# A change to a kernel

A Trainium2 kernel in raw Bass. Each change is traced through the code before it is run; then its result is given, and at the end why.

## The inputs

From the reference program:

~~~python
D_MODEL = 1024
BATCH = 1
SEQ = 256
DEPTH = 2
D_MIX = D_MODEL
HEAD_DIM = 64
A_HEADS = 6
A_DIM = A_HEADS * HEAD_DIM
IDX_HEADS = 4
IDX_DIM = 64
TOPK_MAX = 256
Q_BLOCK = 128
B_HEADS = 6
B_DK = 64
B_DV = 64
B_DIM = B_HEADS * B_DV
HGRN_CHUNK = 64
C_GROUPS = 4
C_DIM = D_MIX - A_DIM - B_DIM
C_GROUP_DIM = C_DIM // C_GROUPS
C_CHUNK = 128
ROPE_THETA = 10000.0
F_DENSE = 2816
N_EXPERTS = 8
TOP_K = 2
F_EXPERT = 3584
N_DENSE = (DEPTH + 1) // 2
N_MOE = DEPTH // 2
EPS = 1e-6
IN_WIDTHS = (A_DIM, HEAD_DIM, HEAD_DIM, IDX_HEADS * IDX_DIM, IDX_DIM, IDX_HEADS, B_HEADS * B_DK, B_HEADS * B_DK, B_HEADS * B_DV, B_HEADS * B_DV, 2 * C_DIM)
IN_DIM = sum(IN_WIDTHS)
N_HEADS = 16
HEAD_DIM_2 = D_MODEL // N_HEADS
HD = N_HEADS * HEAD_DIM_2
ROT_DIM = HEAD_DIM_2 // 4
ROPE_THETA_2 = 500000.0
N_KV_GROUPS = 2
HEADS_PER_GROUP = N_HEADS // N_KV_GROUPS
CMP_LEN = 32
CMP_STRIDE = 16
CMP_HIDDEN = 256
SLC_LEN = 64
SLC_TOPK = 16
WIN = 512
D_FF = 2816
CONV_W = 3
RMS_EPS = 1e-6
def setup_inputs(seed=0):
    out = dict(first_inputs(seed))
    for name, value in second_inputs(seed + 1).items():
        if name != "x":
            out[name + "_2"] = value
    return out
def setup_inputs(seed=0):
    import zlib
    import numpy as np
    out = dict(_drawn_inputs(seed))
    spreads = {}
    factors = {'hgrn_out_norm': 5.776,
     'gmlp_vnorm_g': 6.969,
     'gmlp_vnorm_b': 5.397,
     'gmlp_b_s': 8.0,
     'a_norm_2': 4.771,
     'a_b_f_2': 2.905,
     'a_q_gain_2': 8.0,
     'a_k_gain_2': 7.431,
     'kv_norm_2': 8.0,
     'kc_pe_2': 8.0,
     'vc_pe_2': 62.87,
     'kc_gain_2': 22.422,
     'ks_gain_2': 8.0,
     'kw_gain_2': 8.0,
     'b_norm_2': 8.0,
     'b_b_gate_2': 47.689,
     'b_q_gain_2': 8.0,
     'f_norm_2': 2.732,
     'f_conv_b_2': 5.722}
    for name, (base, spread) in spreads.items():
        noise = np.random.default_rng([zlib.crc32(name.encode()), seed]).standard_normal(out[name].shape)
        drawn = base * np.exp(spread * noise) if base else spread * noise
        out[name] = __import__('jax').numpy.asarray(drawn.astype(out[name].dtype))
    for name, factor in factors.items():
        out[name] = (out[name] * factor).astype(out[name].dtype)
    return out
~~~

## The kernel

This version passes the check below. Parts that the changes do not touch are left out, as marked.

~~~python
from contextlib import ExitStack, contextmanager
import numpy as np
import concourse.bass as bass
from concourse import mybir
F32 = mybir.dt.float32
F32R = mybir.dt.float32r
I32 = mybir.dt.int32
U32 = mybir.dt.uint32
ALU = mybir.AluOpType
ACT = mybir.ActivationFunctionType
AX = mybir.AxisListType
P = 128
D = 1024
# ... lines 14 to 82 left out
class Attention:
    def __init__(self, parts, count, lead=0):
        self.lead = lead
        self.parts, self.nth, self.first, self.last, self._at = [], [], [], [], []
        n = 0
        for kind, nh, W, turn in parts:
            self.parts.append((kind, nh, W))
            self.nth.append(n)
            self.first.append(turn in ("first", "only"))
# ... lines 92 to 121 left out
        before = (dict(self.waited), dict(self.signalled))
# ... lines 123 to 131 left out
def build(nc, a, consts, out):
    with ExitStack() as ctx:
# ... lines 134 to 162 left out
        vec_rows = semaphore("vec_rows")
        vec_wide = semaphore("vec_wide")
        vec_made = semaphore("vec_made")
# ... lines 166 to 226 left out
        rows_ready = semaphore("rows_ready")
# ... lines 228 to 284 left out
        with nc.sbuf_tensor("Z", [P, TB * FA_DIM], F32) as Zf:
# ... lines 286 to 296 left out
        ps = ctx.enter_context(nc.psum_tensor("ps", [P, 8, 512], F32))
# ... lines 298 to 302 left out
        H = Zf[:, 2048:4096].rearrange("p (b n) -> p b n", b=TB)
# ... lines 304 to 351 left out
        mod = ar(3 * D, m=3)
# ... lines 353 to 429 left out
        def pairs_of(bank):
            return ps[:, bank:bank + 2, :].rearrange("p k n -> p (k n)")[:, 0:768]
# ... lines 432 to 438 left out
        both = [("heads", 4, 66, None)] * 2
# ... lines 440 to 446 left out
        six = [(kind, 4, W, turn) for b in range(TB) for kind, W, turn in
               (("few", N_CMP, "first"), ("full", (b + 1) * P, None), ("full", (b + 1) * P, "last"))]
        nsa = Attention(one + one + six + one + six + one + six + six, count, lead=1)
        def columns_of(first, pairs, b):
            return [x[:, first:first + pairs, b * P:(b + 1) * P] for x in (xT_hi, xT_lo)]
# ... lines 452 to 488 left out
        def linears():
# ... lines 490 to 495 left out
            s["fa_in"] = linear_slots(a["a_w_in_2"][0], FA_DIM)
            s["fa_in"] = s["fa_in"][-1:] + s["fa_in"][:-1]
            s["fa_out"] = linear_slots(a["a_w_out_2"][0], D)
            s["kv"] = linear_slots(a["kv_w_2"], KV_DIM)
            for n in "kv":
                w = a[f"{n}c_w1_2"]
                s[f"{n}c"] = [(8, 256, rows(w, 0, 8, 0, 256)), (8, 256, rows(w, 8, 8, 0, 256))]
            s["nsa_in"] = linear_slots(a["b_w_in_2"][0], NSA_DIM)
            s["nsa_out"] = linear_slots(a["b_w_out_2"][0], D)
# ... lines 505 to 511 stand in the diff
        GROUPS = [(e, g) for e in range(N_EXPERTS) for g in range(E_GROUPS)]
        LAST = len(GROUPS) - 1
        def first_slot(i):
            return max(0, 6 * i - 2)
        def gate_slot(g):
            return max(0, 3 * g - 1)
        LEN, BASE = [], {}
        for name in ORDER:
            BASE[name] = len(LEN)
            if name in SL:
                LEN += [nk * nf for nk, nf, _ in SL[name]]
            elif name in ("over", "moe"):
                LEN += [SLOT] * MOE_SLOTS
            else:
                LEN += [SLOT] * (3 * N_GROUPS)
        ROUTED = BASE["over"]
# ... lines 528 to 535 stand in the diff
        def _(sp):
            counts = Counts(sp)
            got, sent = counts.got, counts.sent
            n = 0
            def load(src, nk, nf):
                nonlocal n
                r = n % RAW
                if n >= RAW:
                    sp.wait_ge(w_used, n - RAW + 1)
                dst = raw[:, r, 0:nk * nf].rearrange("p (k f) -> p k f", k=nk)
                sp.dma_start(dst, src).then_inc(raw_full[r], 16)
                n += 1
            def dense(wg, wu, wd):
                def down(g):
                    load(rows(wd, 2 * g, 2, 0, D), 2, D)
                for g in range(N_GROUPS):
                    load(rows(wg, 0, KC, g * DG, DG), KC, DG)
                    load(rows(wu, 0, KC, g * DG, DG), KC, DG)
                    if g:
                        down(g - 1)
                down(N_GROUPS - 1)
            def experts(first, last):
                wg, wu, wd = a["moe_w_gate"][0], a["moe_w_up"][0], a["moe_w_down"][0]
                at = 0
                def part(src, nk, nf):
                    nonlocal at
                    if first <= at < last:
                        load(src, nk, nf)
# ... lines 564 to 574 left out
            for name in ORDER:
                if name in SL:
                    for nk, nf, src in SL[name]:
                        load(src, nk, nf)
                elif name == "ffn0":
                    dense(a["ffn_w_gate"][0], a["ffn_w_up"][0], a["ffn_w_down"][0])
# ... lines 581 to 595 left out
                else:
                    l = int(name[-1])
                    w = a["f_w_up_2"][l]
                    dense(w[:, 0:F_DENSE], w[:, F_DENSE:2 * F_DENSE], a["f_w_down_2"][l])
# ... lines 600 to 604 left out
        def _(pool):
            counts = Counts(pool)
            got, sent = counts.got, counts.sent
            def load(dst, src, sem, **how):
                pool.dma_start(dst, src, **how).then_inc(sem, 16)
# ... lines 610 to 623 left out
            load(posi[:, 0:2], a["positions"][0].rearrange("(b p) -> p b", p=P), ld_first,
                 allow_slow_non_contiguous=True)
            load(posi[:, 2:4], a["positions_2"][0].rearrange("(b p) -> p b", p=P), ld_late,
                 allow_slow_non_contiguous=True)
            ends = a["positions_2"][0].rearrange("(n s) -> n s", s=16)[1:1 + N_CMP, 15:16]
            load(posi[0:N_CMP, 4:5], ends, ld_late, allow_slow_non_contiguous=True)
            load(router, a["moe_w_router"][0].rearrange("(c p) e -> p c e", p=P), ld_first)
            def gain_row(src):
                pool.wait_ge(gain_free, got(gain_free))
# ... lines 633 to 638 stand in the diff
                    gain_row(a["g_norm_mix"][l])
                    pool.wait_ge(lp_free, got(lp_free))
                load(onorm, a["hgrn_out_norm"][l].partition_broadcast(P), ld_lp)
                load(vn_g, a["gmlp_vnorm_g"][l].partition_broadcast(P), ld_lp)
                load(vn_b, a["gmlp_vnorm_b"][l].partition_broadcast(P), ld_lp)
                if l:
# ... lines 645 to 661 stand in the diff
                load(dst, a[name][0].partition_broadcast(P), ld_lp)
            for dst, name in ((ksg, "ks_gain_2"), (kwg, "kw_gain_2"), (kcg, "kc_gain_2")):
                load(dst, a[name].partition_broadcast(P), ld_lp)
            load(bgate, a["b_b_gate_2"][0].partition_broadcast(P), ld_lp)
            load(nqg, a["b_q_gain_2"][0].partition_broadcast(P), ld_lp)
            gain_row(a["a_norm_2"][0])
            def conv_params(l):
                pool.wait_ge(conv_free, got(conv_free))
                load(conv_rows[0:44, 0:3, :], a["f_conv_w_2"][l].rearrange("j (t p) -> t j p", p=P), ld_conv)
# ... lines 671 to 682 left out
        def _(act):
# ... lines 684 to 748 left out
            def to_columns(first=0, bank=0):
                for k in range(first // 2, 4):
                    c = max(first, 2 * k)
                    act.wait_ge(tr_psum, got(tr_psum))
                    act.activation(xT_hi[:, c:2 * k + 2, :],
                                   ps[:, bank + k, :].rearrange("p (k t) -> p k t", k=2)[:, c - 2 * k:2, :],
                                   ACT.Copy).then_inc(xT_hi_ready, 1)
            def square_sums(src):
                for b in range(TB):
                    act.wait_ge(x_ready, got(x_ready))
                    act.activation(H[:, b, :], src[:, b, :], ACT.Square, accum_out=sumsq[:, b:b + 1]).then_inc(sumsq_ready, 1)
# ... lines 760 to 763 left out
            def norm(bank=0):
                square_sums(X)
                root(rstd)
                to_columns(bank=bank)
# ... lines 768 to 810 left out
            def copy_heads(dst, banks, rows_):
                act.wait_ge(heads_tr, got(heads_tr))
                for k, (bank, w) in enumerate(banks):
                    act.activation(dst[0:rows_, 512 * k:512 * k + w], ps[0:rows_, bank, 0:w], ACT.Copy).then_inc(heads_sb, 1)
            def dense(name, conv):
                for g in range(N_GROUPS):
                    k = BASE[name] + gate_slot(g)
                    upto(k + 1 + HI - 1)
                    h = g % 2 * 512
                    if conv:
                        act.wait_ge(conv_done, got(conv_done))
                        gate = cgate[:, h:h + 512]
                    else:
                        act.wait_ge(w_used, k + 1)
                        gate = ps[:, g % 2 * 2, :]
# ... lines 826 to 831 stand in the diff
                        act.wait_ge(w_used, BASE[name] + gate_slot(g - 1) + 3)
                    act.wait_ge(act_prod, got(act_prod))
                    act.activation(aT_hi[:, h // T:h // T + 2, :], act_f[:, h:h + 512].rearrange("p (j t) -> p j t", j=2),
                                   ACT.Copy).then_inc(act_hi, 1)
                upto(BASE[name] + 3 * N_GROUPS - 1 + HI - 1)
            def rotary_sines():
                act.wait_ge(angles_ready, got(angles_ready))
                act.activation(sin1[:, :, :], sin1[:, :, :], ACT.Sin).then_inc(sines, 1)
                act.activation(cos1[:, :, :], cos1[:, :, :], ACT.Sin).then_inc(sines, 1)
# ... lines 841 to 848 left out
            def vec_row(i):
                act.wait_ge(w_used, vec_used(i))
                act.wait_ge(ld_bias[i % 2], 16 * (i // 2 + 1))
                for s in range(2):
                    last = act.activation(vec[64 * s:64 * s + 32, i % 2, :], ps[64 * s:64 * s + 32, VEC_BANK[i], :], ACT.Copy)
                last.then_inc(vec_rows, 1)
            def vec_over_rows(i):
                act.wait_ge(vec_wide, i + 1)
                w = WIDE_BANK[i]
                v = int(VECTORS[i][4]) % 3
                act.activation(mod[:, v, :].rearrange("p (k n) -> p k n", k=2), ps[:, w:w + 2, :],
                               ACT.Copy).then_inc(vec_made, 1)
            def conditioned(l):
                if l == 0:
                    act.wait_ge(vec_clear, 1)
# ... lines 864 to 870 stand in the diff
                act.wait_ge(lf_abs, got(lf_abs))
                act.activation(t, t, ACT.Exp, scale=-1.0).then_inc(lf_exp, 1)
                act.wait_ge(lf_exp, sent(lf_exp))
                act.activation(t, t, ACT.Ln, bias=ones[:, 0:1]).then_inc(lf_ln, 1)
            for l in range(2):
                conditioned(l)
                z = zrows(IN_DIM)
                base = BASE[f"in{l}"]
                upto(base + 5)
# ... lines 880 to 894 left out
                if l:
                    log_of_sigmoid(h_t1)
                copy_heads(headsT.rearrange("p n t -> p (n t)"), [(4, 512), (5, 512), (6, 512), (7, 256)], P)
                act.wait_ge(w_used, base + len(SL[f"in{l}"]))
                act.wait_ge(lin_evac, 6 + 8 * l)
                act.activation(z[:, :, BG:BG + BD], z[:, :, BG:BG + BD], ACT.Silu).then_inc(gate_silu, 1)
                act.activation(z[:, :, CU:CU + 2 * C_DIM], z[:, :, CU:CU + 2 * C_DIM], ACT.Gelu).then_inc(gelu_uv, 1)
                first = 6 * l + 2
                vec_row(first)
# ... lines 904 to 911 stand in the diff
                for level in range(LEVELS + 1):
                    act.wait_ge(decay_sum, got(decay_sum))
# ... lines 914 to 919 stand in the diff
                act.activation(bsT, ps[:, 1, 0:4], ACT.Copy).then_inc(ws_sb, 1)
                root(stat_a[:, 0:12])
                vec_row(6 * l + 5)
                upto(BASE[f"out{l}"] + 1)
                to_columns(3, bank=4)
                linear(f"out{l}")
                square_sums(X)
                root(rstd)
# ... lines 928 to 936 stand in the diff
                    act.activation(H_hi[:, :, :], H[:, :, :], ACT.Copy).then_inc(rows_high, 1)
                    upto(ROUTED + EARLY_HI - 1)
                    act.wait_ge(gate_diff, got(gate_diff))
                    act.activation(ew[:, :, 1], ew[:, :, 0], ACT.Exp).then_inc(gate_exp, 1)
                    act.wait_ge(overflow_known, 1)
                    more_than_128 = act.value_load(overflow[0:1, 0:1], min_val=0, max_val=1)
                    stop[0] = BASE["moe"] + EARLY_HI
                    with act.If(more_than_128 > 0):
                        experts(overflow_pass, BASE["over"])
# ... lines 946 to 957 left out
            to_columns(bank=4)
# ... lines 959 to 971 left out
            def conv_layer(name):
# ... lines 973 to 975 left out
                dense(name, True)
# ... lines 977 to 979 left out
            to_columns(bank=4)
# ... lines 981 to 1012 left out
        def _(pe):
# ... lines 1014 to 1026 left out
            def linear(name, blocks=TB, between={}):
# ... lines 1028 to 1030 left out
                while i < len(slots):
# ... lines 1032 to 1035 left out
                    for part in range(per):
                        hi, lo = slot(nk)
                        for k in range(nk):
                            c = part * nk + k
                            columns(c)
                            for b in range(blocks):
# ... lines 1042 to 1050 left out
            def vector(i):
                out_ = ps[:, VEC_BANK[i], :]
                for q in range(KC // 2):
                    k = n[0]
                    assert k == BASE[VECTORS[i]] + q
                    pe.wait_ge(raw_full[k % RAW], 16 * (k // RAW + 1))
                    n[0] += 1
                    w = raw[:, k % RAW, :].rearrange("p (c s f) -> p c s f", c=2, s=2)
                    for c in range(2):
                        for s in range(2):
                            last = pe.matmul(out_[HD * s:HD * s + HD, :],
                                             condT[:, 2 * q + c:2 * q + c + 1].to_broadcast([P, HD]), w[:, c, s, :],
                                             start=q == 0 and c == 0, stop=q == KC // 2 - 1 and c == 1)
                    last.then_inc(w_used, 1)
            def over_rows(i):
                pe.wait_ge(vec_rows, i + 1)
                for s in range(2):
                    rows_ = slice(HD * s, HD * s + HD)
# ... lines 1069 to 1074 stand in the diff
            due = []
            def columns(c):
# ... lines 1077 to 1084 stand in the diff
                        for c in range(max(first, 2 * k), 2 * k + 2):
                            last = pe.transpose(ps[:, bank + k, (c % 2) * T + b * P:(c % 2) * T + (b + 1) * P],
                                                src[:, b, c * P:(c + 1) * P], ident)
                        if b == TB - 1:
                            last.then_inc(tr_psum, 1)
                assert not due
                due.extend(range(first // 2, 4))
            def attend(at, bufs, Ts, ops, rows_made=None):
                def transposed(i):
# ... lines 1094 to 1126 left out
                def sums(i):
# ... lines 1128 to 1134 left out
                    if at.first[i] and o >= 2:
                        pe.wait_ge(att_taken, o - 1)
                    n_v, shared = nh // 2, len(v) == 1
                    for parity in range(2):
                        out_ = ps[HD * parity:HD * parity + HD, 2 + o % 2, :]
                        for j in range(1 if shared else n_v):
                            w = n_v * P if shared else P
                            for c in range(nch):
                                x = ((c * 2 + parity) * n_v + j) * P
                                last = pe.matmul(out_[:, j * P:j * P + w], v[0 if shared else 2 * j + parity](c),
                                                 Ts[s % 2][0:kw, x:x + w], start=at.first[i] and c == 0,
# ... lines 1146 to 1160 left out
            def dense(first=None):
                def hidden(g, m):
                    hi, lo = slot(KC)
                    for j in range(2):
                        for c in range(KC):
                            columns(c)
                            last = three(ps[:, g % 2 * 2 + m, j * T:(j + 1) * T], hi[:, c, j * P:(j + 1) * P],
                                         lo[:, c, j * P:(j + 1) * P], xT_hi[:, c, :], xT_lo[:, c, :],
                                         c == 0, c == KC - 1)
                    last.then_inc(w_used, 1)
                def down(g):
                    pe.wait_ge(act_ready, got(act_ready))
                    hi, lo = slot(2)
                    for k in range(2):
                        j = g % 2 * 2 + k
                        for b in range(TB):
                            for half in range(2):
                                last = three(ps[:, 4 + 2 * b + half, :], aT_hi[:, j, b * P:(b + 1) * P],
                                             aT_lo[:, j, b * P:(b + 1) * P], hi[:, k, half * 512:(half + 1) * 512],
                                             lo[:, k, half * 512:(half + 1) * 512], g == 0 and k == 0,
                                             g == N_GROUPS - 1 and k == 1)
                    last.then_inc(w_used, 1)
                for g in range(N_GROUPS):
                    for m in range(2):
                        hidden(g, m)
                    if g == 0 and first:
                        first()
                    if g:
                        down(g - 1)
                down(N_GROUPS - 1)
            def experts(to):
                def rows_slot(e, bank, part):
                    x0 = e % 2 * P
                    hi, lo = slot(4)
                    for k in range(4):
                        c = 4 * part + k
                        last = three(ps[:, bank, :], xT_hi[:, c, x0:x0 + P], xT_lo[:, c, x0:x0 + P], hi[:, k, :],
# ... lines 1198 to 1268 left out
                    scatter(N_EXPERTS - 1, b)
                pe.wait_ge(to.taken, 2 * N_EXPERTS)
            pe.wait_ge(ld_ident, 16)
            pe.wait_ge(cond_silu, got(cond_silu))
            pe.transpose(ps[:, 7, 0:KC], cond_rows, ident[0:KC, 0:KC]).then_inc(cond_tr, 1)
            for _ in range(8):
                pe.matmul(ps[:, 6, 0:P], ident, ident, start=True, stop=True)
            for l in range(2):
                if l == 0:
# ... lines 1278 to 1285 stand in the diff
                    pe.wait_ge(heads_ready, got(heads_ready))
                    for i, col in enumerate([AQ, AQ + P, AQ + 2 * P, None, IQ, IQ + P, None]):
                        for b in range(TB):
                            x = k_twice[:, i // 4, b].rearrange("p s d -> p (s d)") if col is None else z[:, b, col:col + P]
                            last = pe.transpose(ps[:, 4 + i // 2, (i % 2) * T + b * P:(i % 2) * T + (b + 1) * P], x, ident)
                    last.then_inc(heads_tr, 1)
                linear(f"in{l}", between={4: head_columns})
                pe.wait_ge(heads_sb, got(heads_sb, 4))
                for b in range(TB):
                    W = (b + 1) * P
                    for h in range(IDX_HEADS):
                        last = pe.matmul(ps[:, 4 + 2 * b + h % 2, (h // 2) * 256:(h // 2) * 256 + W],
                                         of_head(headsT, h)[:, 4 + h // 2, b * P:(b + 1) * P],
                                         of_head(headsT, h)[:, 6, 0:W], start=True, stop=True)
                    last.then_inc(idx_scores, 1)
                pe.wait_ge(lin_evac, got(lin_evac, 0))
                first = 6 * l + 2
                vector(first)
# ... lines 1304 to 1315 stand in the diff
                     [lambda c: z[:, c, AV:AV + HD]], None)
                    for b in range(TB) for hb in range(2)])
                pe.wait_ge(rec_rows, got(rec_rows))
                u = 0
                for src, c0 in ((z, BQ), (h_kk, 0)):
                    for c in range(c0, c0 + BD, P):
                        for b in range(TB):
                            last = pe.transpose(ps[:, 5 + u // 4, (u % 4) * P:(u % 4 + 1) * P], src[:, b, c:c + P], ident)
                            u += 1
# ... lines 1325 to 1333 left out
                def products(level):
                    W = h_W[:, level % 2, :]
                    bank = 4 + 2 * (level % 2)
                    for h in range(B_HEADS):
                        w = of_head(W[:, h // 2 * T:(h // 2 + 1) * T], h)
                        if level == LEVELS:
                            last = pe.matmul(ps[:, bank + h % 2, h // 2 * P:(h // 2 + 1) * P], w[:, 0:P], w[:, P:T],
                                             start=True, stop=True)
                            continue
                        for b in range(TB):
                            u = h // 2 * TB + b
                            x = w[:, b * P:(b + 1) * P]
                            last = pe.matmul(ps[:, bank + h % 2, u * HD:(u + 1) * HD], x, halves(x, level)[1],
# ... lines 1347 to 1360 left out
                    pe.wait_ge(weighted, got(weighted, 2))
                    products(level)
                    if level + 2 <= LEVELS:
                        decays(level + 2)
                pe.wait_ge(rec_att, got(rec_att))
                for h in range(B_HEADS):
                    v = [z[:, b, BI + h * HD:BI + (h + 1) * HD] for b in range(TB)]
                    A = [h_A[:, (h % 2 * 6 + h // 2 * TB + b) * P:][:, 0:P] for b in range(TB)]
                    pe.matmul(ps[:, 6, h * HD:(h + 1) * HD], A[0], v[0], start=True, stop=True)
# ... lines 1370 to 1377 stand in the diff
                pe.wait_ge(ws_sb, got(ws_sb, 2))
                pe.wait_ge(v_normed, got(v_normed))
                for b in range(TB):
                    for g in range(C_GROUPS):
                        c = CU + C_DIM + g * HD
                        last = pe.matmul(ps[:, 2 + b, g * HD:(g + 1) * HD], wsT[:, g, :], z[:, b, c:c + HD],
                                         start=True, stop=True)
                last.then_inc(spatial, 1)
                to_columns(mix, 3, bank=4, blocks=False)
                linear(f"out{l}")
# ... lines 1388 to 1396 stand in the diff
                        for x in (xT_hi, xT_lo):
                            last = pe.matmul(ps[0:N_EXPERTS, 4, 0:T], router[:, c, :], x[:, c, :].bitcast(F32),
                                             start=c == 0 and x is xT_hi, stop=c == KC - 1 and x is xT_lo)
                    last.then_inc(router_rows, 1)
                    turns(1, 6)
                    pe.wait_ge(router_sb, got(router_sb))
                    for b in range(TB):
                        last = pe.transpose(ps[:, 5, 32 + b * N_EXPERTS:32 + (b + 1) * N_EXPERTS],
                                            logits_of[:, b * P:(b + 1) * P], ident[0:N_EXPERTS, 0:N_EXPERTS])
# ... lines 1406 to 1425 left out
            to_columns(H, bank=4)
# ... lines 1427 to 1435 left out
            def fa_rows(hb):
                return [lambda h, b, src=src: src[:, b, (4 * hb + h) * 66:(4 * hb + h + 1) * 66] for src in (qa, ka)]
# ... lines 1438 to 1447 left out
            def conv_layer(l):
# ... lines 1449 to 1454 left out
                to_columns(H, bank=4)
                dense()
            conv_layer(0)
            turns(5, 2)
            to_columns(H, bank=4)
            linear("kv")
            to_columns(H, bank=4)
# ... lines 1462 to 1532 left out
        def _(dve):
# ... lines 1534 to 1576 left out
            def to_columns(first=0, bank=0):
                for k in range(first // 2, 4):
                    c = max(first, 2 * k)
                    dve.wait_ge(xT_hi_ready, got(xT_hi_ready))
                    dve.tensor_tensor(xT_lo[:, c:2 * k + 2, :],
                                      ps[:, bank + k, :].rearrange("p (k t) -> p k t", k=2)[:, c - 2 * k:2, :],
                                      xT_hi[:, c:2 * k + 2, :].bitcast(F32), ALU.subtract).then_inc(xT_ready, 1)
# ... lines 1584 to 1597 left out
            def scale_with_gain():
                gain_loaded()
                stt(mod[:, 1, :], mod[:, 1, :], 1.0, gain, ALU.add, ALU.mult)
            def norm_rows(adaptive):
                scale = mod[:, 1, :] if adaptive else gain
                for b in range(TB):
                    last = dve.scalar_tensor_tensor(H[:, b, :], X[:, b, :], rstd[:, b:b + 1], scale, ALU.mult, ALU.mult)
                    if adaptive:
                        step(last)
                        last = dve.tensor_tensor(H[:, b, :], H[:, b, :], mod[:, 0, :], ALU.add)
                    last.then_inc(rows_ready, 1)
                    dve.wait_ge(rows_ready, sent(rows_ready))
            def norm():
# ... lines 1611 to 1613 left out
                to_columns(bank=4)
# ... lines 1615 to 1617 left out
            def into_rows(z):
                def evac(gi, bank, f, nf):
                    step(dve.tensor_copy(z[:, 0, f:f + nf], ps[:, bank, 0:nf]))
                    dve.tensor_copy(z[:, 1, f:f + nf], ps[:, bank + 1, 0:nf]).then_inc(lin_evac, 1)
                    dve.wait_ge(lin_evac, sent(lin_evac))
                return evac
            def into_residual(gate):
                def evac(gi, bank, f, nf):
                    for b in range(TB):
                        if gate:
                            tt(mix[:, b, f:f + nf], ps[:, bank + b, 0:nf], mod[:, 2, f:f + nf], ALU.mult)
                            ins = dve.tensor_tensor(X[:, b, f:f + nf], X[:, b, f:f + nf], mix[:, b, f:f + nf], ALU.add)
                        else:
                            ins = dve.tensor_tensor(X[:, b, f:f + nf], X[:, b, f:f + nf], ps[:, bank + b, 0:nf], ALU.add)
# ... lines 1632 to 1638 left out
                return evac
            def normed_for_mixers(l):
                if l == 0:
                    dve.wait_ge(ld_x, 16)
                    beat().then_inc(x_ready, 2)
                    dve.wait_ge(x_ready, sent(x_ready, 2))
                inv_rms()
                if l == 0:
                    gain_loaded()
# ... lines 1648 to 1660 stand in the diff
            def first_angles():
                dve.wait_ge(ld_const, 16)
                dve.wait_ge(ld_first, 32)
                step(dve.tensor_copy(posf[:, 0:2], posi[:, 0:2]))
                for b in range(TB):
                    angles(posf[:, b:b + 1], const[:, C_INV1:C_INV1 + 32], 32, sin1[:, b, :], cos1[:, b, :])
                beat().then_inc(angles_ready, 1)
                dve.wait_ge(angles_ready, sent(angles_ready))
            def second_angles():
# ... lines 1670 to 1753 left out
            def dense(name, conv):
                for g in range(N_GROUPS):
                    k = BASE[name] + gate_slot(g)
                    h = g % 2 * 512
                    cols = slice(h, h + 512)
                    upto(k + 2)
                    up = ps[:, g % 2 * 2 + 1, :]
                    if conv:
                        for m, dst in ((0, cgate), (1, cval)):
                            dve.wait_ge(w_used, k + m + 1)
                            for j in range(2):
                                c = m * 22 + 2 * g + j
                                w = [convT[:, t * 44 + c:t * 44 + c + 1] for t in range(4)]
                                last = taps(dst[:, h + j * T:h + (j + 1) * T],
                                            ps[:, g % 2 * 2 + m, j * T:(j + 1) * T], w)
                                if j == 0 or m == 1:
                                    step(last)
                                else:
                                    last.then_inc(conv_done, 1)
                            if m == 0:
                                upto(k + 1 + 2)
                        up = cval[:, cols]
                    else:
                        upto(k + 1 + 2)
                        dve.wait_ge(w_used, k + 2)
# ... lines 1779 to 1785 stand in the diff
                    dve.wait_ge(act_hi, got(act_hi))
                    dve.tensor_tensor(aT_lo[:, h // T:h // T + 2, :], act_f[:, cols].rearrange("p (j t) -> p j t", j=2),
                                      aT_hi[:, h // T:h // T + 2, :].bitcast(F32), ALU.subtract).then_inc(act_ready, 1)
                upto(BASE[name] + 3 * N_GROUPS - 1 + 2)
                dve.wait_ge(w_used, BASE[name] + 3 * N_GROUPS)
            def experts(to, base):
                iota = const[:, C_IOTA:C_IOTA + P]
                def product(k):
                    dve.wait_ge(w_used, k + 1)
# ... lines 1795 to 1862 left out
            def add_gated(of):
                for b in range(TB):
                    tt(acc[:, b, :].rearrange("p (k n) -> p k n", k=2), of(b),
                       mod[:, 2, :].rearrange("p (k n) -> p k n", k=2), ALU.mult)
# ... lines 1867 to 1875 left out
            for l in range(2):
# ... lines 1877 to 2031 left out
                dve.tensor_tensor(mix[:, :, 2 * BD:D], g_t, z[:, :, CU:CU + C_DIM], ALU.mult).then_inc(rows_ready, 1)
                dve.wait_ge(rows_ready, sent(rows_ready))
                beat().then_inc(lp_free, 1)
                dve.wait_ge(lp_free, sent(lp_free))
                beat().then_inc(gain_free, 1)
                dve.wait_ge(gain_free, sent(gain_free))
                upto(BASE[f"out{l}"])
                to_columns(3, bank=4)
                def shift_and_scale():
# ... lines 2041 to 2047 stand in the diff
                gain_taken()
                if l == 0:
                    upto(BASE["ffn0"])
                to_columns()
                if l == 0:
                    upto(BASE["ffn0"] + 1)
                if l == 0:
                    dense("ffn0", False)
                else:
                    stop[0] = ROUTED + EARLY_LO
                    dve.wait_ge(rows_high, 1)
                    dve.tensor_tensor(H_lo[:, :, :], H[:, :, :], H_hi[:, :, :].bitcast(F32), ALU.subtract).then_inc(rows_low, 1)
# ... lines 2060 to 2094 left out
                        ts(place, place, float(P), ALU.subtract)
                        experts(overflow_pass, BASE["over"])
                        upto(BASE["moe"] + EARLY_LO - 1)
                        ts(place, place, float(P), ALU.add)
                    added = counts.signalled[dve_step] - made
                    with dve.Else():
                        for sem, total, more in ((w_lo_ready, ROUTED + EARLY_LO - len(WHOLE), MOE_SLOTS), (dve_step, made, added)):
                            dve.wait_ge(sem, total)
                            dve.sem_inc(sem, more)
# ... lines 2104 to 2110 stand in the diff
            dve.wait_ge(ld_gain, gains[0])
            for b in range(TB):
                dve.scalar_tensor_tensor(X[:, b, :], X[:, b, :], rstd[:, b:b + 1], gain, ALU.mult,
                                         ALU.mult).then_inc(x_ready, 1)
                dve.wait_ge(x_ready, sent(x_ready))
            beat().then_inc(gain_free, 1)
            dve.wait_ge(gain_free, sent(gain_free))
            lp_loads += 128
            dve.wait_ge(ld_lp, lp_loads)
# ... lines 2120 to 2173 left out
            def conv_layer(name):
# ... lines 2175 to 2177 left out
                dense(name, True)
# ... lines 2179 to 2187 left out
            for b in range(TB):
                dve.scalar_tensor_tensor(H[:, b, :], X[:, b, :], rstd[:, b:b + 1], gain_n, ALU.mult,
                                         ALU.mult).then_inc(rows_ready, 1)
                dve.wait_ge(rows_ready, sent(rows_ready))
            linear("kv", into_rows(zk))
            to_columns(bank=4)
# ... lines 2194 to 2228 left out
            def blocks():
                dve.wait_ge(raw_sb, got(raw_sb, 4))
                for i in range(2):
                    for side in range(2):
                        part = slice(side * HD, (side + 1) * HD)
                        src = rawT[i][part, :].rearrange("p (g n l s) -> p s l g n", g=2, l=8, s=2)[:, side]
                        for half in range(2):
                            o = blk32[i][part, 8 * half:8 * half + 8, :].rearrange("p l (g n) -> p l g n", g=2)
                            w = peT[i][part, 8 * half:8 * half + 8].unsqueeze(2).unsqueeze(2)
                            tt(o, src[:, :, :, half:half + N_CMP], w.to_broadcast([HD, 8, 2, N_CMP]), ALU.add)
# ... lines 2239 to 2244 left out
            linear("nsa_in", into_rows(zn), between={0: blocks})
# ... lines 2246 to 2318 left out
~~~

## The check

Each version is built for the chip and then run in the instruction-level simulator with its race detector on. The run must end, and the outputs must be finite and agree with the reference within bounds. A version can fail by a data race, a semaphore race, a deadlock, NaN or inf, wrong values, a read of memory that it has not written, or a refusal by the build. The simulator fills memory that was never written with NaN and refuses most reads of bytes that still belong to an earlier tile.

## Change 1, to the kernel above

~~~diff
--- before.py
+++ after.py
@@ -505,7 +505,7 @@
             return s
         SL = linears()
         N_GROUPS = F_DENSE // DG
-        ORDER = ["ada01", "ada00", "in0", "ada02", "ada04", "ada03", "ada05", "out0", "ada11", "ffn0", "ada10", "in1",
+        ORDER = ["ada01", "ada00", "in0", "ada02", "ada04", "ada03", "ada05", "out0", "ada11", "ada10", "ffn0", "in1",
                  "ada12", "ada14", "ada13", "ada15", "out1", "over", "moe",
                  "fa_in", "fa_out", "conv0", "kv", "nsa_in", "kc", "vc", "nsa_out", "conv1"]
         E_GROUPS = F_EXPERT // FG
@@ -528,8 +528,8 @@
         EARLY, EARLY_HI, EARLY_LO = RAW, HI, 2
         VECTORS = [name for name in ORDER if name.startswith("ada")]
         WHOLE = [BASE[name] + i for name in VECTORS for i in range(len(SL[name]))]
-        VEC_BANK = [0, 1, 0, 1, 0, 4, 5, 0, 0, 1, 0, 4]
-        WIDE_BANK = [4, 2, 2, 2, 2, 6, 4, 2, 2, 2, 2, 6]
+        VEC_BANK = [0, 1, 0, 1, 0, 4, 5, 4, 0, 1, 0, 4]
+        WIDE_BANK = [4, 2, 2, 2, 0, 6, 4, 6, 2, 2, 0, 6]
         def vec_used(i):
             return BASE[VECTORS[i]] + len(SL[VECTORS[i]])
         @block.sync
@@ -633,6 +633,8 @@
                 load(gain, src.partition_broadcast(P), ld_gain)
             def next_bias(i):
                 pool.wait_ge(vec_wide, i - 1)
+                if i == 8:
+                    pool.wait_ge(vec_wide, 8)
                 bias_rows(i)
             for l in range(2):
                 if l:
@@ -645,17 +647,18 @@
                     pool.wait_ge(w_used, BASE["ffn0"] + 3 * N_GROUPS)
                     pool.memset(vec[:, :, :], 0.0).then_inc(vec_clear, 1)
                     pool.wait_ge(vec_clear, 2)
-                    next_bias(7)
                     pool.wait_ge(lb_free, got(lb_free))
                     load(lb_rows, a["hgrn_lb_logits"].partition_broadcast(P), ld_lb)
-                for i in range(6 * l + 2, 6 * l + 6):
+                for i in range(6 * l + 2, 6 * l + 5):
                     next_bias(i)
                 pool.wait_ge(ws_free, got(ws_free))
                 load(ws, a["gmlp_w_s"][l].rearrange("g t s -> t g s"), ld_ws)
                 load(bs_rows, a["gmlp_b_s"][l], ld_ws)
+                next_bias(6 * l + 5)
                 gain_row(a["g_norm_ffn"][l])
                 if l == 0:
                     next_bias(6)
+                    next_bias(7)
             gain_row(a["g_final"])
             pool.wait_ge(lp_free, got(lp_free))
             for dst, name in ((qg, "a_q_gain_2"), (kg, "a_k_gain_2"), (bf_b, "a_b_f_2")):
@@ -826,6 +829,7 @@
                     act.activation(act_g[:, h:h + 512], gate, ACT.Silu).then_inc(silu_done, 1)
                     if name == "ffn0" and g == 0:
                         vec_over_rows(6)
+                        vec_over_rows(7)
                     if name == "ffn0" and g == 4:
                         second_sines()
                     if g >= 2:
@@ -864,7 +868,8 @@
                     vec_row(0)
                 square_sums(X)
                 root(rstd)
-                vec_row(6 * l + 1)
+                if l == 0:
+                    vec_row(1)
                 upto(BASE[f"in{l}"])
                 to_columns(bank=4)
             def log_of_sigmoid(t):
@@ -904,8 +909,6 @@
                 vec_row(first + 1)
                 vec_over_rows(first)
                 vec_row(first + 2)
-                vec_over_rows(first + 1)
-                vec_over_rows(first + 2)
                 attend(dsa[l], att_bufs, att_T, dsa_places)
                 act.wait_ge(rec_tr, got(rec_tr))
                 act.activation(h_QK, ps[:, 5:8, :].rearrange("p k n -> p (k n)"), ACT.Copy).then_inc(rec_cols, 1)
@@ -914,6 +917,8 @@
                     if level >= 2:
                         act.wait_ge(level_prod, (LEVELS + 2) * l + level)
                     act.activation(h_W[:, level % 2, :], pairs_of(2 * (level % 2)), ACT.Exp).then_inc(decay, 1)
+                vec_over_rows(first + 1)
+                vec_over_rows(first + 2)
                 root(stat_b[:, 0:2])
                 act.wait_ge(ws_tr, got(ws_tr))
                 act.activation(wsT.rearrange("p g n -> p (g n)"), ps[:, 0, :], ACT.Copy).then_inc(ws_sb, 1)
@@ -928,9 +933,11 @@
                 vec_over_rows(6 * l + 5)
                 if l == 0:
                     upto(BASE["ffn0"])
+                if l == 0:
+                    vec_row(6)
                 to_columns()
                 if l == 0:
-                    vec_row(6)
+                    vec_row(7)
                     dense("ffn0", False)
                 else:
                     stop[0] = ROUTED + EARLY_HI
@@ -1069,6 +1076,11 @@
                     last = pe.matmul(ps[:, WIDE_BANK[i] + s, :], two_rows[rows_, :].to_broadcast([HD, P]),
                                      vec[rows_, i % 2, :], start=True, stop=True)
                 last.then_inc(vec_wide, 1)
+            def layer_1_vectors():
+                pe.wait_ge(vec_rows, 8)
+                over_rows(6)
+                pe.wait_ge(vec_made, 4)
+                over_rows(7)
             def turns(n_, bank):
                 for _ in range(n_):
                     pe.matmul(ps[:, bank, :], ident, const[:, 0:FG], start=True, stop=True)
@@ -1077,8 +1089,10 @@
                 while due and due[0] <= c // 2:
                     pe.wait_ge(xT_ready, got(xT_ready))
                     due.pop(0)
-            def to_columns(src, first=0, bank=0, blocks=True):
+            def to_columns(src, first=0, bank=0, blocks=True, beside=None):
                 for b in range(TB):
+                    if b and beside:
+                        beside()
                     if b == 0 or blocks:
                         pe.wait_ge(rows_ready, got(rows_ready))
                     for k in range(first // 2, 4):
@@ -1278,8 +1292,8 @@
                     pe.wait_ge(cond_cols, got(cond_cols))
                     vector(0)
                     over_rows(0)
-                vector(6 * l + 1)
-                over_rows(6 * l + 1)
+                    vector(1)
+                    over_rows(1)
                 to_columns(H, bank=4)
                 z = zrows(IN_DIM)
                 def head_columns():
@@ -1304,12 +1318,9 @@
                 vector(first + 1)
                 over_rows(first)
                 vector(first + 2)
-                pe.wait_ge(vec_made, 5 * l + 1)
-                over_rows(first + 1)
-                pe.wait_ge(vec_made, 5 * l + 2)
-                over_rows(first + 2)
                 pe.wait_ge(idx_taken, got(idx_taken))
-                pe.wait_ge(vec_made, 5 * l + 3)
+                pe.wait_ge(vec_made, 6 * l + 1)
+                pe.wait_ge(vec_rows, first + 3)
                 attend(dsa[l], att_bufs, att_T, [
                     (lambda h, b=b, hb=hb: of_head(headsT, h)[:, 2 * hb + h // 2, b * P:(b + 1) * P],
                      lambda h, b=b: of_head(headsT, h)[:, 3, 0:(b + 1) * P],
@@ -1370,8 +1381,11 @@
                     pe.matmul(ps[:, 7, h * HD:(h + 1) * HD], h_AX[:, (h % 2 * 3 + h // 2) * P:][:, 0:P], v[0], start=True, stop=False)
                     last = pe.matmul(ps[:, 7, h * HD:(h + 1) * HD], A[1], v[1], start=False, stop=True)
                 last.then_inc(o_out, 1)
+                over_rows(first + 1)
+                over_rows(first + 2)
                 vector(6 * l + 5)
                 pe.wait_ge(ws_masked, got(ws_masked))
+                pe.wait_ge(vec_made, 6 * l + 3)
                 for g in range(C_GROUPS):
                     pe.transpose(ps[:, 0, g * P:(g + 1) * P], ws[:, g, :], ident)
                 pe.transpose(ps[:, 1, 0:4], bs_rows, ident[0:4, 0:4]).then_inc(ws_tr, 1)
@@ -1388,9 +1402,9 @@
                 if l == 0:
                     vector(6)
                 over_rows(6 * l + 5)
-                to_columns(H)
+                to_columns(H, beside=(lambda: vector(7)) if l == 0 else None)
                 if l == 0:
-                    dense(lambda: over_rows(6))
+                    dense(layer_1_vectors)
                 else:
                     for c in range(KC):
                         columns(c)
@@ -1648,13 +1662,13 @@
                     dve.wait_ge(vec_wide, 1)
                     two = [x.rearrange("p (k n) -> p k n", k=2) for x in (mod[:, 1, :], gain)]
                     stt(two[0], ps[:, WIDE_BANK[0]:WIDE_BANK[0] + 2, :], 1.0, two[1], ALU.add, ALU.mult)
-                shift = WIDE_BANK[6 * l + 1]
+                shift = ps[:, WIDE_BANK[1]:WIDE_BANK[1] + 2, :] if l == 0 else mod[:, 0, :].rearrange("p (k n) -> p k n", k=2)
                 for b in range(TB):
                     stt(H[:, b, :], X[:, b, :], rstd[:, b:b + 1], mod[:, 1, :], ALU.mult, ALU.mult)
                     h = H[:, b, :].rearrange("p (k n) -> p k n", k=2)
-                    if b == 0:
-                        dve.wait_ge(vec_wide, 6 * l + 2)
-                    dve.tensor_tensor(h, h, ps[:, shift:shift + 2, :], ALU.add).then_inc(rows_ready, 1)
+                    if l == 0 and b == 0:
+                        dve.wait_ge(vec_wide, 2)
+                    dve.tensor_tensor(h, h, shift, ALU.add).then_inc(rows_ready, 1)
                     dve.wait_ge(rows_ready, sent(rows_ready))
                 upto(BASE[f"in{l}"])
                 to_columns(bank=4)
@@ -1779,7 +1793,7 @@
                     if name == "ffn0" and g == 3:
                         second_angles()
                     if name == "ffn0" and g == 5:
-                        dve.wait_ge(vec_made, 5)
+                        dve.wait_ge(vec_made, 6)
                         scale_with_gain()
                     dve.wait_ge(silu_done, got(silu_done))
                     dve.tensor_tensor(act_f[:, cols], act_g[:, cols], up, ALU.mult).then_inc(act_prod, 1)
@@ -2041,7 +2055,7 @@
                     scale_with_gain()
                     if l:
                         step(dve.memset(acc, 0.0))
-                dve.wait_ge(vec_made, 5 * l + 3)
+                dve.wait_ge(vec_made, 6 * l + 3)
                 linear(f"out{l}", into_residual(True), {0: shift_and_scale})
                 inv_rms()
                 norm_rows(True)
@@ -2104,7 +2118,7 @@
                             dve.wait_ge(sem, total + more)
                     stop[0] = len(LEN)
                     experts(main_pass, BASE["moe"])
-                dve.wait_ge(vec_made, 5 * l + 4)
+                dve.wait_ge(vec_made, 6 * l + 4)
                 add_gated(sums if l == 0 else lambda b: acc[:, b, :].rearrange("p (k n) -> p k n", k=2))
             inv_rms()
             gains[0] += 16
~~~

### Trace

1. Hunks in order.
   - `ORDER`: `ada10` moves ahead of `ffn0`.
   - `VEC_BANK[7]` goes 0→4. `WIDE_BANK[4]` and `[10]` go 2→0, and `[7]` goes 2→6.
   - Pool: `next_bias(8)` gains a wait on `vec_wide` 8; bias 7 is loaded in layer 0; bias `6l+5` is loaded after the `ws` loads.
   - ACT: `vec_over_rows(7)` joins `ffn0` g=0; `vec_row(7)` leaves layer 1; `vec_over_rows(first+1)` and `(first+2)` go behind the decay loop; `vec_row(6)` precedes `to_columns` and `vec_row(7)` follows it.
   - PE: new `layer_1_vectors` and `beside`; vector 7 runs between two transpose blocks; wide products first+1 and first+2 move behind `o_out`; the waits before `attend` change, and one is added before the `ws` transposes.
   - DVE: the layer 1 shift comes from `mod[:, 0, :]`; `vec_made` targets become 6, 6l+3 and 6l+4.

2. Is the numbering still consistent? `VECTORS` stays 01, 00, 02, 04, 03, 05, 11, 10, 12, 14, 13, 15, because `ada11` precedes `ada10` in both orders. The PE stream after `out0` is vector(6), vector(7), dense, which matches `ada11`, `ada10`, `ffn0`. Layer 1 then goes straight to `in1`. The assertion `k == BASE[VECTORS[i]] + q` holds.

3. Counts of `vec_made`. ACT calls `vec_over_rows` for 2, 3, 4, 5, 6, 7 (1 to 6), then 8, 9, 10, 11 (7 to 10). `6l+1` is 1 and 7 (vectors 2 and 8). `6l+3` is 3 and 9 (vectors 4 and 10). `6l+4` is 4 and 10 (vectors 5 and 11). The g=5 target of 6 is vector 7. PE's `vec_wide` and ACT's `vec_rows` both rise in vector order, so `i + 1` stays the right target.

4. Layer 0 before attention. PE runs vector(2) in bank 0, vector(3) in bank 1, over_rows(2) in banks 2 and 3, then vector(4) in bank 0. over_rows(2) waits `vec_rows` 3, so bank 0 has been read before vector(4). ACT's vec_row(4) needs bias 4, whose load waits `vec_wide` 3, so slot 0 of `vec` is free. PE then waits `vec_made` 1 (banks 2 and 3 read) and `vec_rows` 5 (banks 0 and 1 read). ACT does all of that before its own `attend`, so there is no cycle. Layer 1 gives 7 and 11 in the same way.

5. Can `vec` keep vectors 3 and 4 through attention and the recurrence? Its address is not printed. Old Pool code could load bias 5 into slot 1 in that span, and the cleared rows had to last to over_rows(5) without a new memset, so the passing version already kept content in `vec` there.

6. Banks at the moved over_rows(3) (2, 3) and over_rows(4) (0, 1). ACT's `pairs_of(2 * (level % 2))` reads these banks for the decays. PE waits `weighted` for each level up to `LEVELS`, then `rec_att`, and only then issues `o_out` into 6 and 7. If `weighted` follows the ACT exponent, as its role in products implies, the reads are over; its DVE lines are left out. Afterwards `pe.wait_ge(vec_made, 6 * l + 3)` protects bank 0 and 1 for the `ws` transposes, and also 2 and 3 for the spatial products.

7. Does ACT stall something PE needs? ACT now waits `vec_wide` 4 and 5 between the last decay and `root(stat_b[:, 0:2])`. Those increments come after `o_out`, which needs `rec_att`. A cycle would arise only if DVE waited for the root of `stat_b` before giving `rec_att`. The DVE lines are left out. The printed consumer of that normalisation is PE's `v_normed` wait, which comes after `o_out`; no printed line shows a cycle. This remains open.

8. Pool stalls. next_bias(5) waits `vec_wide` 4, now late. The `ws` and `bs_rows` loads that PE needs for `ws_tr` come before it, so they are not held. `gain_row(g_norm_ffn)` comes after and is needed only in `shift_and_scale`, during `out0`. vec_row(5) follows `root(stat_a)` on ACT, and its bias needs over_rows(3). No cycle appears.

9. Vectors 6 and 7 around `ffn0`. PE: vector(6) in bank 5; over_rows(5) in 6 and 7 waits `vec_rows` 6, so bank 4 of vector(5) has been read; block 0 is transposed into 0 to 3; vector(7) goes to bank 4; then block 1. ACT's vec_row(6) needs only vector(6) and bias 6. `to_columns` needs `tr_psum`, given after vector(7), which waits only for raw loads. vec_row(7) needs bias 7, whose load waits `vec_wide` 6, already given by over_rows(5). `ld_bias[1]` reaches 64 with biases 1, 3, 5, 7.

10. `layer_1_vectors`: `vec_rows` 8 means banks 5 and 4 have been read before over_rows(6) writes 4 and 5. `vec_made` 4 means ACT has read 6 and 7 of vector 5 before over_rows(7). Both were issued on ACT before `dense`. ACT g=0 reads 4 to 7 ahead of its `act_hi`, and DVE's `act_ready` follows `act_hi`. PE's down(0) waits `act_ready`; the Trainium skill gives ScalarE a strict FIFO queue, so the sums in 4 to 7 start after those reads.

11. Does writing `mod[:, 0]` and `mod[:, 1]` in `ffn0` spoil readers? `norm_rows(True)` read them before its `rows_ready`; PE waited for both blocks before hidden(0) and over_rows(6). Gate `mod[:, 2]` is untouched until vector 8, after `in1`. DVE's g=5 wait covers vector 7, so the layer 1 shift is ready. The new view `[P, 2, 512]` in SBUF matches `h`, and all its partitions start at 0. Vectors 9 and 10 overwrite `mod` only after the layer 1 recurrence.

12. Pool's memset of `vec` waits for the end of `ffn0`, later on PE than over_rows(6) and (7). MATMULs complete in program order by the Trainium skill's tensor page, so the rows have been read. The memset hints that `ffn0` reuses those bytes; slot 1 is now live until over_rows(7) in g=0. Slot 0 was live at the same point already, but the overlap for slot 1 is not printed.

13. Weight look-ahead. `dense` ends with `upto(... HI - 1)`, now reaching `in1` slots instead of whole `ada10` slots. `conv0` followed by `kv` is the same pattern with the same function, and the last slot to be freed belongs to down(9), whose activations ACT has already made. ACT's `upto(BASE["ffn0"])` before vec_row(6) needs at most PE's vectors 6 and 7, and neither waits for it.

14. Weighing. Counts, banks and bias order agree throughout the printed lines. The riskiest access is over_rows(3) and (4) in banks 0 to 3, closed by PE's `weighted` and `rec_att` waits and, towards `ws`, by `vec_made` 6l+3. The unseen DVE order around `stat_b` leaves a possible deadlock, and the unseen placement of `vec` a possible race. The forecast is a pass.

Verdict before the run: it passes the check (chance of passing: 70 in 100).

### Result

The version passed the check.

## Why change 1 passed

A near version failed with a data race:

~~~text
PsumBankConflict: PSUM bank conflict (core 0): Activation READ(ps) and the earlier PE WRITE(ps) both use PSUM bank 6, partitions 0-31, and nothing orders them: the earlier instruction is PE instruction #813 and engine Activation is only synchronized with PE instructions through #800.
Prior Instruction I-6967 :  PE Matmult wait:S[raw_full3]>=128 out=[dt.float32@ps_set+3072:[[4096, 64], [1, 512]]] in=[dt.float32@raw_set+6144:[[12288, 128], [1, 512]], dt.float32@small_set+624:[[704, 128], [0, 64]]] start_tensor_calc=False stop_tensor_calc=False tile_size=(128, 64) tile_position=(0, 0) 
[cut]
~~~

From that version to this one:

~~~diff
--- before.py
+++ after.py
@@ -529,5 +529,5 @@
         VECTORS = [name for name in ORDER if name.startswith("ada")]
         WHOLE = [BASE[name] + i for name in VECTORS for i in range(len(SL[name]))]
-        VEC_BANK = [0, 1, 0, 1, 0, 4, 5, 6, 0, 1, 0, 4]
+        VEC_BANK = [0, 1, 0, 1, 0, 4, 5, 4, 0, 1, 0, 4]
         WIDE_BANK = [4, 2, 2, 2, 0, 6, 4, 6, 2, 2, 0, 6]
         def vec_used(i):
@@ -650,9 +650,10 @@
                     pool.wait_ge(lb_free, got(lb_free))
                     load(lb_rows, a["hgrn_lb_logits"].partition_broadcast(P), ld_lb)
-                for i in range(6 * l + 2, 6 * l + 6):
+                for i in range(6 * l + 2, 6 * l + 5):
                     next_bias(i)
                 pool.wait_ge(ws_free, got(ws_free))
                 load(ws, a["gmlp_w_s"][l].rearrange("g t s -> t g s"), ld_ws)
                 load(bs_rows, a["gmlp_b_s"][l], ld_ws)
+                next_bias(6 * l + 5)
                 gain_row(a["g_norm_ffn"][l])
                 if l == 0:
@@ -1076,4 +1077,9 @@
                                      vec[rows_, i % 2, :], start=True, stop=True)
                 last.then_inc(vec_wide, 1)
+            def layer_1_vectors():
+                pe.wait_ge(vec_rows, 8)
+                over_rows(6)
+                pe.wait_ge(vec_made, 4)
+                over_rows(7)
             def turns(n_, bank):
                 for _ in range(n_):
@@ -1399,5 +1405,5 @@
                 to_columns(H, beside=(lambda: vector(7)) if l == 0 else None)
                 if l == 0:
-                    dense(lambda: (over_rows(6), over_rows(7)))
+                    dense(layer_1_vectors)
                 else:
                     for c in range(KC):
~~~

The place most likely to break is `vector(7)`, which now runs between the two blocks of `to_columns(H, beside=...)`. Its bank must not be one that ACT may still be reading. `over_rows(5)` has just filled banks 6 and 7, and `vec_over_rows(5)` reads them on ACT; PE does not wait for that read before `vector(7)`.

The near version had `VEC_BANK[7] = 6`. Its message names a PE write at `ps_set+3072`, which is 6 × 512, so bank 6, with 64 output partitions and `start_tensor_calc=False`. ACT was synchronized with PE only through #800. After `over_rows(5)`, eight transposes and the four matmuls of q = 0 make twelve, so #813 is likely the first of q = 1, and the ACT read is likely `vec_over_rows(5)`.

Bank 4 avoids this. Its earlier vector, 5, was read before `over_rows(5)`, by the wait for `vec_rows` 6. The first `rows_ready` wait also precedes `vector(7)`.

Bank 4 is then a target of `over_rows(6)`, which `pe.wait_ge(vec_rows, 8)` guards; `pe.wait_ge(vec_made, 4)` guards banks 6 and 7. Omitting either with bank 4 was not run.

The rule comes from the message and from the PSUM page of the Trainium skill: two engines on one bank and quadrant must be ordered.

On a chip. No chip run of this version is shown, and a pass in the simulator leaves that open.

The trace in hindsight. The forecast was right. Steps 9 and 10 decided it: bank 4 already read, then `vec_rows` 8 and `vec_made` 4 before the wide products. Recounted: `vec_made` 1 to 6, then 7 to 10; `ld_bias[1]` 64.

Step 9 clears bank 4 of vector 5 only; the `rows_ready` wait before `vector(7)` is a further closing line it does not name. Step 14 puts the greatest risk at `over_rows(3)` and `(4)`, while the near run broke at `vector(7)`.

Steps 6 and 7 rest on left-out DVE lines, 12 on the unprinted placement of `vec`, 13 on the unprinted `upto`. Step 10 takes completion from a FIFO queue. The pass settles, for the simulator, the doubts about `stat_b` and `vec`.

To carry over. When a matmul into PSUM is moved earlier on PE, list every bank another engine may still be reading at that point, and find the wait on PE that follows that read. When its bank is changed to avoid one reader, recheck the next writer of the new bank.
